# A change to a kernel

A Trainium2 kernel in Tile for eight cores. Each change is traced through the code before it is run; then its result is given, and at the end why.

## The inputs

From the reference program:

~~~python
D_MODEL = 1024
BATCH = 1
SEQ = 512
DEPTH = 2
GRID_W = 64
CTX_LEN = 256
EPS = 1e-6
N_HEADS = 8
N_KV_HEADS = 2
GQA_GROUP = N_HEADS // N_KV_HEADS
HEAD_DIM = 64
AXIS_DIM = HEAD_DIM // 2
ATT_W = N_HEADS * HEAD_DIM
KV_W = N_KV_HEADS * HEAD_DIM
ATT_SCALE = HEAD_DIM ** -0.5
ROPE_THETA = 10000.0
Q_BLOCK = 128
SC_W = 512
CONV_K = 3
HY_W = 512
HY_ORDER = 2
HY_BANDS = 16
HY_EMB = 1 + 2 * HY_BANDS
HY_FH = 64
HY_FAST_DECAY = 0.3
HY_SLOW_DECAY = 1.5
HY_DECAY_TARGET = 1e-2
PEER_HEADS = 8
PEER_NKEYS = 128
PEER_N = PEER_NKEYS * PEER_NKEYS
PEER_DK = 128
PEER_TOPK = 16
PEER_CHUNK = 128
Q0 = 0
K0 = Q0 + ATT_W
V0 = K0 + KV_W
SC0 = V0 + KV_W
HY0 = SC0 + 3 * SC_W
GT0 = HY0 + (HY_ORDER + 1) * HY_W
IN_W = GT0 + 3 * D_MODEL
kernel_name = 'hybrid_attn_conv_hyena_peer_dit'
~~~

## The kernel

This version passes the check below. Parts that the changes do not touch are left out, as marked.

~~~python
import math
import numpy as np
import concourse.bass as bass
from concourse import mybir
F32 = mybir.dt.float32
F16 = mybir.dt.float16
BF16 = mybir.dt.bfloat16
I32 = mybir.dt.int32
AF = mybir.ActivationFunctionType
OP = mybir.AluOpType
AX = mybir.AxisListType
RG = [list(range(8))]
EPS = 1e-6
ALL = ("core_a", "core_b", "hbm")
Q0, K0, V0, SC0, HY0, GT0 = 0, 512, 640, 768, 2304, 3840
def input_shard_spec():
    return {
        "w_mod": (None, None, ALL),
        "b_mod": (None, ALL),
        "peer_u": (None, ALL, None),
        "peer_v": (None, ALL, None),
        "hy_decay": (None, None, ALL),
        "hy_bias": (None, None, ALL),
        "sc_conv_w": (None, None, ALL),
    }
def _dft(L):
    t = np.arange(L)[:, None].astype(np.float64)
    f = (np.arange(L)[None, :] + 0.5) * (2 * np.pi / (2 * L))
    c, s = np.cos(t * f), -np.sin(t * f)
    tc_n = L // 128
    fw = np.stack([c, s], 1).reshape(tc_n, 128, 2, L).transpose(1, 0, 2, 3)
    iv = np.stack([c.T, s.T], 1).reshape(tc_n, 128, 2, L).transpose(1, 0, 2, 3)
    return np.ascontiguousarray(fw).astype(np.float16), np.ascontiguousarray(iv).astype(np.float16)
def _ztab(L):
    t = np.linspace(0.0, 1.0, L, dtype=np.float32)[:, None]
    w = (2.0 * math.pi * np.arange(L, dtype=np.float32)[:, None] / L).astype(np.float32)
    b = np.linspace(1e-4, 15, 16, dtype=np.float32)[None, :]
    z = np.concatenate([t, np.cos(b * w), -np.sin(b * w)], -1)
    return np.ascontiguousarray(z.T).astype(np.float32)
def _rope():
    inv = 10000.0 ** (-np.arange(0, 32, 2, dtype=np.float64) / 32)
    pos = np.arange(512)
    out = np.zeros((512, 2, 64))
    for half, p in enumerate((pos // 64, pos % 64)):
        ang = p[:, None] * inv[None, :]
        for k in range(2):
            s = slice(half * 32 + k * 16, half * 32 + k * 16 + 16)
            out[:, 0, s] = np.cos(ang)
            out[:, 1, s] = np.sin(ang) * (-1 if k == 0 else 1)
    return np.ascontiguousarray(out.reshape(4, 128, 128).transpose(1, 0, 2)).astype(np.float32)
def kernel(tc, ins, outs):
    nc = tc.nc
    out_ap = outs[0]
    pid = nc.sync.partition_id()
    V, S, G, T = nc.vector, nc.scalar, nc.gpsimd, nc.tensor
    def exch(dst, src, **kw):
        with tc.collective(replica_groups=RG, shared_outs=[dst], sems=1) as cc:
            (sem,) = cc.sems
            inc = cc.remote_dma_broadcast_einops(dst, src, remote_sem=sem, **kw)
            cc.wait_inc(sem, inc, acquire=[dst])
    from contextlib import ExitStack
    es = ExitStack()
    perm = es.enter_context(tc.tile_pool(name="perm", bufs=1))
    psum = es.enter_context(tc.tile_pool(name="psum", bufs=1, space=bass.MemoryType.PSUM))
    def ps(shape, dt=F32, bufs=8):
        return psum.tile(shape, dt, tag="ps", bufs=bufs, name="ps", padded_shape=None)
    def rsqrt_ip(pool, x, shape, tag):
        y = pool.tile(shape, F32, name=tag + "y", tag=tag + "y")
        t = pool.tile(shape, F32, name=tag + "t", tag=tag + "t")
        y, t = y[:], t[:]
        V.tensor_scalar(out=y.bitcast(I32), in0=x.bitcast(I32), scalar1=-0.5, scalar2=float(0x5F3759DF),
                        op0=OP.mult, op1=OP.add)
        for it in range(2):
            V.tensor_tensor(out=t, in0=y, in1=y, op=OP.mult)
            V.scalar_tensor_tensor(out=t, in0=t, scalar=-0.5, in1=x, op0=OP.mult, op1=OP.mult)
            V.scalar_tensor_tensor(out=y if it < 1 else x, in0=t, scalar=1.5, in1=y, op0=OP.add, op1=OP.mult)
    ident = perm.tile([128, 128], F32, name="ident")
    G.memset(ident[:], 0.0)
    G.affine_select(out=ident[:], in_=ident[:], compare_op=OP.not_equal, fill=1.0, base=0,
                    pattern=[[-1, 128]], channel_multiplier=1)
    identb = perm.tile([128, 128], BF16, name="identb")
    V.tensor_copy(identb[:], ident[:])
    identh = perm.tile([128, 128], F16, name="identh")
    V.tensor_copy(identh[:], ident[:])
    onesf = perm.tile([128, 128], F32, name="onesf")
    V.memset(onesf[:], 1.0)
    onesb = perm.tile([128, 128], BF16, name="onesb")
    V.memset(onesb[:], 1.0)
    rows = perm.tile([60, 128], BF16, name="rows")
    V.memset(rows[:], 0.0)
    G.dma_start(rows[40:52, :], ins["b_mod"].rearrange("l (k p) -> (l k) p", p=128))
    for i, nm in enumerate(("hy_b1", "hy_f1", "hy_b2", "hy_f2")):
        G.dma_start(rows[52 + 2 * i:54 + 2 * i, 0:64], ins[nm][:, :])
    G.dma_start(rows[0:16, :], ins["g_norm1"].rearrange("l (k p) -> (l k) p", p=128))
    G.dma_start(rows[16:32, :], ins["g_norm2"].rearrange("l (k p) -> (l k) p", p=128))
    G.dma_start(rows[32:40, :], ins["g_final"].rearrange("(k p) -> k p", p=128))
    iota128 = perm.tile([96, 128], I32, name="iota128")
    iotaX = perm.tile([128, 128, 8], F16, name="iotaX")
    vecs = perm.tile([128, 60], F32, name="vecs")
    w_in_t, wst = {}, {}
    def load_w_in(l):
        t = perm.tile([128, 8, 1024], BF16, tag="w_in", name="w_in")
        w = ins["w_in"]
        cols = [(Q0 + pid * 64, 64), (K0 + (pid // 4) * 64, 64), (V0 + (pid // 4) * 64, 64),
                (HY0 + pid * 64, 64), (HY0 + 512 + pid * 64, 64),
                (SC0 + 1024 + pid * 64, 64), (HY0 + 1024 + pid * 64, 64),
                (SC0 + 512 + pid * 64, 64), (SC0 + pid * 64, 64),
                (GT0 + pid * 128, 128), (GT0 + 1024 + pid * 128, 128), (GT0 + 2048 + pid * 128, 128)]
        o = 0
        for off, n in cols:
            nc.sync.dma_start(t[:, :, o:o + n],
                              w[l, :, bass.ds(off, n)].rearrange("(k p) n -> p k n", p=128))
            o += n
        w_in_t[l] = t
    def load_wbr(l):
        t = perm.tile([128, 3, 4, 1024], BF16, tag="wbr", name="wbr")
        for i, br in enumerate(("w_br_att", "w_br_sc", "w_br_hy")):
            nc.sync.dma_start(t[:, i], ins[br][l].rearrange("(p q) d -> p q d", q=4))
        return t
    def load_rows(name, l, tag, dst=None):
        if dst is None:
            dst = perm.tile([128, 8, 1024], BF16, tag=tag, name=tag + "r")
        for i in range(2):
            nc.sync.dma_start(dst[:, 4 * i:4 * i + 4, :],
                              ins[name][l, 512 * i:512 * i + 512, :].rearrange("(k p) d -> p k d", p=128))
        return dst
    modT = [perm.tile([128, 48, 2], F32, name=f"modT{l}") for l in range(2)]
    boot = perm.tile([128, 16384], BF16, tag="uT", name="boot")
    wm0 = boot[:, 0:6144].rearrange("p (k n) -> p k n", k=8)
    xt = boot[:, 6144:12288].rearrange("p (j n) -> p j n", j=6)
    filt0 = tc.tile_pool(name="filt0", bufs=1)
    fp0 = filt0.__enter__()
    zt = fp0.tile([33, 768], F32, name="zt")
    S.dma_start(zt[:], nc.inline_tensor(np.concatenate([_ztab(512), _ztab(256)], 1), name="zt")[:, :])
    w12b = fp0.tile([64, 2, 2, 64], BF16, name="w12b")
    S.dma_start(w12b[0:33, :, 0], ins["hy_w1"].rearrange("l k n -> k l n"))
    S.dma_start(w12b[:, :, 1], ins["hy_w2"].rearrange("l k n -> k l n"))
    tt = np.concatenate([np.linspace(0.0, 1.0, L, dtype=np.float32).reshape(-1, 128) for L in (512, 256)], 0).T
    tneg = fp0.tile([128, 6], F32, name="tneg")
    S.dma_start(tneg[:], nc.inline_tensor(np.ascontiguousarray(-tt), name="tneg")[:, :])
    decb = fp0.tile([128, 2, 2, 64], BF16, name="decb")
    S.dma_start(decb[:], ins["hy_decay"][:, :, :].partition_broadcast(128))
    hbias = perm.tile([128, 2, 2, 64], BF16, name="hbias")
    S.dma_start(hbias[:], ins["hy_bias"][:, :, :].partition_broadcast(128))
    w3b = fp0.tile([64, 2, 256], BF16, name="w3b")
    crow = perm.tile([16, 128], BF16, name="crow")
    nc.sync.dma_start(crow[0:8, :], ins["c"].rearrange("o (k p) -> (o k) p", p=128))
    nc.sync.dma_start(crow[8:16, :], ins["c_ctx"].rearrange("(k p) -> k p", p=128))
    for l in range(2):
        nc.sync.dma_start(w3b[:, l].rearrange("p (o n) -> p o n", o=4),
                          ins["hy_w3"][l].rearrange("k (o n) -> k o n", o=4)[:, :, bass.ds(pid * 64, 64)])
    for i in range(2):
        nc.sync.dma_start(wm0[:, 4 * i:4 * i + 4],
                          ins["w_mod"][0, 512 * i:512 * i + 512].rearrange("(k p) n -> p k n", p=128))
    nc.sync.dma_start(xt[:, 0:4], ins["x"][0].rearrange("(j p) d -> p j d", p=128))
    nc.sync.dma_start(xt[:, 4:6], ins["ctx"][0].rearrange("(j p) d -> p j d", p=128))
    cT = perm.tile([128, 8, 4], F16, name="cT")
    th = perm.tile([16, 128], F32, name="th")
    S.activation(th[:], crow[:], AF.Tanh, scale=0.5)
    sil = perm.tile([16, 128], F32, name="sil")
    V.tensor_scalar(out=sil[:], in0=th[:], scalar1=1.0, scalar2=0.5, op0=OP.add, op1=OP.mult)
    V.tensor_tensor(out=sil[:], in0=sil[:], in1=crow[:], op=OP.mult)
    cp = ps([128, 16])
    T.transpose(cp[:], sil[:], ident[0:16, 0:16])
    cpv = cp[:].rearrange("p (c k) -> p k c", c=2)
    V.tensor_copy(cT[:, :, 0:2], cpv)
    V.tensor_tensor(out=cT[:, :, 2:4], in0=cpv, in1=cT[:, :, 0:2], op=OP.subtract)
    def modulation(l, wm):
        mown = perm.tile([128, 6, 2], F32, name=f"mown{l}")
        mall = perm.tile([128, 8, 12], F32, name=f"mall{l}")
        mps = ps([128, 6, 4])
        for j in range(6):
            for k in range(8):
                T.matmul(mps[:, j, :], lhsT=wm[:, k, j * 128:(j + 1) * 128], rhs=cT[:, k, :],
                         start=(k == 0), stop=(k == 7))
        V.tensor_tensor(out=mown[:], in0=mps[:, :, 0:2],
                        in1=vecs[:, 40 + 6 * l:46 + 6 * l].unsqueeze(2).to_broadcast([128, 6, 2]), op=OP.add)
        V.tensor_tensor(out=mown[:], in0=mown[:], in1=mps[:, :, 2:4], op=OP.add)
        exch(mall[:], mown[:].rearrange("p j c -> p (j c)"), repeat="R p f -> S p R f")
        return mall
    def modulation_end(l, mall):
        m = modT[l]
        V.tensor_copy(m[:].rearrange("p (r j) c -> p r (j c)", r=8), mall[:])
        for base, row in ((8, 8 * l), (32, 16 + 8 * l)):
            sl = m[:, base:base + 8, :]
            V.tensor_scalar(out=sl, in0=sl, scalar1=1.0, scalar2=None, op0=OP.add)
            V.tensor_tensor(out=sl, in0=sl, in1=vecs[:, row:row + 8].unsqueeze(2).to_broadcast([128, 8, 2]),
                            op=OP.mult)
    vecp = ps([128, 60], BF16)
    T.transpose(vecp[:], rows[:], identb[0:60, 0:60])
    V.tensor_copy(vecs[:], vecp[:])
    SH1, SC1, GT1, SH2, SC2, GT2 = 0, 8, 16, 24, 32, 40
    def expand(pool, l, base, n, name, t=None):
        if t is None:
            t = pool.tile([128, 8, 96], F32, name=name, tag=name)
        V.tensor_copy(t[:, :, 0:64], modT[l][:, base:base + 8, 0:1].to_broadcast([128, 8, 64]))
        if n == 96:
            V.tensor_copy(t[:, :, 64:96], modT[l][:, base:base + 8, 1:2].to_broadcast([128, 8, 32]))
        return t
    w12f = fp0.tile([64, 2, 2, 64], F32, name="w12f")
    V.tensor_copy(w12f[0:33, :, 0], w12b[0:33, :, 0])
    V.tensor_copy(w12f[:, :, 1], w12b[:, :, 1])
    w3f = fp0.tile([64, 2, 256], F32, name="w3f")
    V.tensor_copy(w3f[:], w3b[:])
    ff = fp0.tile([64, 4], F32, name="ff")
    for i in range(2):
        V.tensor_scalar(out=ff[:, 2 * i:2 * i + 2], in0=vecs[0:64, 54 + 4 * i:56 + 4 * i], scalar1=1.0 / (2 * math.pi),
                        scalar2=None, op0=OP.mult)
    adec = fp0.tile([128, 2, 2, 64], F32, name="adec")
    S.activation(adec[:], decb[:], AF.Abs)
    filt = {}
    def filter_taps(l):
        segs = [(0, 512), (512, 256)] if l == 0 else [(0, 512)]
        W = 768 if l == 0 else 512
        nt = W // 128
        cur, kk = zt, 33
        M = 12582912.0
        for st in range(2):
            u = fp0.tile([64, 768], F32, name="u", tag="u")
            for o, L in segs:
                pz = ps([64, L])
                T.matmul(pz[:], lhsT=w12f[0:kk, l, st], rhs=cur[0:kk, o:o + L], start=True, stop=True)
                V.tensor_scalar(out=u[:, o:o + L], in0=pz[:], scalar1=vecs[0:64, 52 + 4 * st + l:53 + 4 * st + l],
                                scalar2=ff[:, 2 * st + l:2 * st + l + 1], op0=OP.add, op1=OP.mult)
            kq = fp0.tile([64, 768], F32, name="kq", tag="kq")
            V.tensor_scalar(out=kq[:, 0:W], in0=u[:, 0:W], scalar1=M, scalar2=None, op0=OP.add)
            V.scalar_tensor_tensor(out=u[:, 0:W], in0=kq[:, 0:W], scalar=M, in1=u[:, 0:W],
                                   op0=OP.subtract, op1=OP.subtract)
            hs = fp0.tile([64, 768], F32, name="hs", tag="hs", bufs=2)
            S.activation(hs[:, 0:W], u[:, 0:W], AF.Sin, scale=-6.283185)
            cur, kk = hs, 64
            yield
        hm = fp0.tile([128, 6, 2, 2, 64], F32, name="hm", tag="u")
        for t in range(nt):
            ph = ps([128, 256])
            T.matmul(ph[:], lhsT=cur[:, t * 128:(t + 1) * 128], rhs=w3f[:, l], start=True, stop=True)
            win = fp0.tile([128, 2, 64], F32, name="win", tag="win", bufs=2)
            S.activation(win[:], adec[:, l], AF.Exp, scale=tneg[:, t:t + 1])
            V.tensor_tensor(out=hm[:, t], in0=ph[:].rearrange("p (o d c) -> p o d c", o=2, d=2),
                            in1=win[:].unsqueeze(2).to_broadcast([128, 2, 2, 64]), op=OP.mult)
            if t % 2:
                yield
        habs = fp0.tile([128, 6, 256], F32, name="habs", tag="kq")
        S.activation(habs[:, 0:nt], hm[:, 0:nt].rearrange("p t o d c -> p t (o d c)"), AF.Abs)
        for o, L in segs:
            t0, n = o // 128, L // 128
            pn = ps([128, 256])
            for t in range(n):
                T.matmul(pn[:], lhsT=onesf[:], rhs=habs[:, t0 + t], start=(t == 0), stop=(t == n - 1))
            rn = rns[(l, L)].rearrange("p (o c) -> p o c", o=2)
            pnv = pn[:].rearrange("p (o d c) -> p o d c", o=2, d=2)
            V.tensor_copy(rn, pnv[:, :, 0, :])
            V.tensor_tensor(out=rn, in0=rn, in1=pnv[:, :, 1, :], op=OP.add)
            V.reciprocal(rn, rn)
            V.memset(hm[0:1, t0, :, 1, :], 0.0)
            for i, op in enumerate((OP.add, OP.subtract)):
                V.tensor_tensor(out=abs_[(l, L)][:, i].rearrange("p t (o c) -> p t o c", o=2),
                                in0=hm[:, t0:t0 + n, :, 0, :], in1=hm[:, t0:t0 + n, :, 1, :], op=op)
            yield
    def filter_dft(l, L, fw):
        nt = L // 128
        K = perm.tile([128, nt, 3, 2, 64], F32, name=f"K{l}_{L}")
        filt[(l, L)] = K
        rn = rns[(l, L)].unsqueeze(1).to_broadcast([128, 2, 128])
        bias = hbias[:, l].rearrange("p o c -> p (o c)").unsqueeze(1).to_broadcast([128, 2, 128])
        for f2 in range(nt // 2):
            pk = ps([128, 2, 2, 128])
# ... lines 268 to 276 left out
            V.tensor_tensor(out=Kf[:, :, 0], in0=Kf[:, :, 0], in1=bias, op=OP.add)
            S.activation(Kf[:, :, 2], Kf[:, :, 1], AF.Copy, scale=-1.0)
            yield
        filt_done[l].add(L)
    xT = perm.tile([128, 8, 96], F32, name="xT")
    def rstd_of(pool, src, n, mid=None):
        sq = pool.tile([128, 8, 96], BF16, name="sq", tag="sq")
        S.activation(sq[:, :, 0:n], src, AF.Square)
        if mid is not None:
            mid()
        pr = ps([128, 96])
        for k in range(8):
            T.matmul(pr[:, 0:n], lhsT=onesb[:], rhs=sq[:, k, 0:n], start=(k == 0), stop=(k == 7))
        r = pool.tile([128, 96], F32, name="rs", tag="rs")
        V.tensor_scalar(out=r[:, 0:n], in0=pr[:, 0:n], scalar1=1.0 / 1024, scalar2=EPS, op0=OP.mult, op1=OP.add)
        rsqrt_ip(pool, r[:, 0:n], [128, n], "rq")
        return r
    def mix(l, apo, ap, hall, hlo, dft):
        nown = 96 if l == 0 else 64
        wi = w_in_t[l]
        seqs = [("L", 512, 0, 64, 1)] + ([("C", 256, 64, 96, 0)] if l == 0 else [])
        ysend = apo.tile([64, 8, 3, nown], F16, name="ysend", tag="ysend")
        gsend = apo.tile([128, 8, 3, nown], F16, name="gsend", tag="gsend")
        cwr = ap.tile([8, 128], BF16, name="cwr", tag="cwr")
        V.memset(cwr[:], 0.0)
        hw, hb, sw = ins["hy_conv_w"], ins["hy_conv_b"], ins["sc_conv_w"]
        nc.sync.dma_start(cwr[0:3, 0:64], hw[l, :, bass.ds(pid * 64, 64)])
        nc.sync.dma_start(cwr[0:3, 64:128], hw[l, :, bass.ds(512 + pid * 64, 64)])
        nc.sync.dma_start(cwr[3:4, 0:64], hb[l:l + 1, bass.ds(pid * 64, 64)])
        nc.sync.dma_start(cwr[3:4, 64:128], hb[l:l + 1, bass.ds(512 + pid * 64, 64)])
        nc.sync.dma_start(cwr[4:7, 0:64], sw[l])
        nc.sync.dma_start(cwr[4:7, 64:128], hw[l, :, bass.ds(1024 + pid * 64, 64)])
        nc.sync.dma_start(cwr[7:8, 64:128], hb[l:l + 1, bass.ds(1024 + pid * 64, 64)])
        gain = ap.tile([128, 2, 64], BF16, name="gain", tag="gain")
        G.dma_start(gain[:, 0, :], ins["q_gain"][l].partition_broadcast(128))
        G.dma_start(gain[:, 1, :], ins["k_gain"][l].partition_broadcast(128))
        rope = ap.tile([128, 4, 2, 64], F32, name="rope", tag="rope")
        G.dma_start(rope[:].rearrange("p a b c -> p a (b c)"), nc.inline_tensor(_rope(), name=f"rope{l}")[:, :, :])
        qkr = ap.tile([128, 4, 2, 64], F32, name="qkr", tag="qkr")
        vv = ap.tile([128, 6, 64], F16, name="vv", tag="vv")
        ssq = ap.tile([128, 6, 2], F32, name="ssq", tag="ssq")
        sqj = ap.tile([128, 6, 128], F32, name="sqj", tag="pT")
        raw = ap.tile([128, 6, 128], F32, name="raw", tag="raw")
# ... lines 320 to 338 left out
        qT = ap.tile([128 if split else 64, 768], F16, name="qT", tag=f"qT{l}")
        kT = ap.tile([128 if split else 64, 768], F16, name="kT", tag=f"kT{l}")
        klo = ap.tile([64, 768], F16, name="klo", tag="klo") if split else None
        def attn():
            S.activation(sqj[:], raw[:], AF.Square)
            V.reduce_sum(out=ssq[:].rearrange("p j q -> p (j q)"),
                         in_=sqj[:].rearrange("p j (q c) -> p (j q) c", q=2), axis=AX.X)
            rs = ap.tile([128, 6, 2], F32, name="rsqk", tag="rsqk")
            V.tensor_scalar(out=rs[:], in0=ssq[:], scalar1=1.0 / 64, scalar2=EPS, op0=OP.mult, op1=OP.add)
            rsqrt_ip(ap, rs[:].rearrange("p a b -> p (a b)"), [128, 12], "rq12")
            rawv = raw[:].rearrange("p j (q c) -> p (j q) c", q=2)
            V.tensor_tensor(out=rawv, in0=rawv,
                            in1=rs[:].rearrange("p j q -> p (j q)").unsqueeze(2).to_broadcast([128, 12, 64]), op=OP.mult)
            yield
            V.tensor_tensor(out=raw[:], in0=raw[:],
                            in1=gain[:].rearrange("p q c -> p (q c)").unsqueeze(1).to_broadcast([128, 6, 128]), op=OP.mult)
            rawq = raw[:].rearrange("p j (q c) -> p j q c", q=2)
            rt = ap.tile([128, 4, 2, 64], F32, name="rt", tag="pT")
            for qk in range(2):
                V.tensor_tensor(out=qkr[:, :, qk], in0=rawq[:, 0:4, qk], in1=rope[:, :, 0], op=OP.mult)
                for kk in range(2):
                    o = rt[:, :, qk].rearrange("p j (h k c) -> p j h k c", h=2, k=2)[:, :, :, kk, :]
                    i0 = rawq[:, 0:4, qk].rearrange("p j (h k c) -> p j h k c", h=2, k=2)[:, :, :, 1 - kk, :]
                    i1 = rope[:, :, 1].rearrange("p j (h k c) -> p j h k c", h=2, k=2)[:, :, :, kk, :]
                    V.tensor_tensor(out=o, in0=i0, in1=i1, op=OP.mult)
            V.tensor_tensor(out=qkr[:], in0=qkr[:], in1=rt[:], op=OP.add)
            yield
            for qk, dst in ((0, qT), (1, kT)):
                for g0, gn in ((0, 4), (4, 2)):
                    pt = ps([64, 512])
                    for j in range(g0, g0 + gn):
                        T.transpose(pt[:, (j - g0) * 128:(j - g0 + 1) * 128], qkr[:, j, qk] if j < 4 else rawq[:, j, qk], ident[:])
                    sl = slice(g0 * 128, (g0 + gn) * 128)
                    n = gn * 128
                    S.activation(dst[0:64, sl], pt[:, 0:n], AF.Copy)
                    if split:
                        if qk == 0:
                            V.tensor_tensor(out=dst[64:128, sl], in0=pt[:, 0:n], in1=dst[0:64, sl], op=OP.subtract)
                        else:
                            V.tensor_copy(dst[64:128, sl], dst[0:64, sl])
                            V.tensor_tensor(out=klo[:, sl], in0=pt[:, 0:n], in1=dst[0:64, sl], op=OP.subtract)
                    yield
            yield
            yield from attend([0, 1, 2, 3], [(0, 512), (512, 256)], [0, 1, 2, 3, 4, 5], ysend[:, :, 0, 0:64])
            if l == 0:
                yield from attend([4, 5], [(512, 256)], [4, 5], ysend[:, :, 0, 64:96])
        def attend(qtiles, kranges, ktiles, outs_):
            nk = sum(n for _, n in kranges)
            nq = len(qtiles) * 128
            pT = ap.tile([128, 6, 512], F16, name="pT", tag="pT", bufs=1)
            def scores(qt):
                sl = slice(qt * 128, qt * 128 + 128)
                pss = []
                mx = ap.tile([128, 4], F32, name="mx", tag="mx", bufs=3)
                for i, (k0, kn) in enumerate(kranges):
                    pp = ps([128, 512])
                    T.matmul(pp[:, 0:kn], lhsT=qT[:, sl], rhs=kT[:, k0:k0 + kn], start=True, stop=not split)
                    if split:
                        T.matmul(pp[:, 0:kn], lhsT=qT[0:64, sl], rhs=klo[:, k0:k0 + kn], start=False, stop=True)
                    V.reduce_max(out=mx[:, i:i + 1], in_=pp[:, 0:kn], axis=AX.X)
                    pss.append(pp)
                return pss, mx
            nxt = scores(qtiles[0])
            yield
            for qi, qt in enumerate(qtiles):
# ... lines 404 to 407 left out
                sm = ap.tile([128, 4], F32, name="sm", tag="sm", bufs=3)
                P = ap.tile([128, 768], F16, name="P", tag="P", bufs=2)
# ... lines 410 to 427 left out
            po = ps([64, 512])
            for i, kt in enumerate(ktiles):
                T.matmul(po[:, 0:nq], lhsT=vv[:, kt], rhs=pT[:, i, 0:nq], start=(i == 0), stop=(i == len(ktiles) - 1))
            S.activation(outs_, po[:, 0:nq].rearrange("p (s t) -> p s t", s=8), AF.Copy)
        pcw = ps([128, 8], BF16)
        T.transpose(pcw[:], cwr[:], identb[0:8, 0:8])
        cw = ap.tile([128, 8], F32, name="cw", tag="cw")
        V.tensor_copy(cw[:], pcw[:])
        def conv3(dst, src, w):
            S.activation(dst, src, AF.Identity, scale=cw[:, w + 1:w + 2], bias=cw[:, w + 3:w + 4])
            n = dst.shape[1]
            V.scalar_tensor_tensor(out=dst[:, 1:n], in0=src[:, 0:n - 1], scalar=cw[:, w:w + 1], in1=dst[:, 1:n],
                                   op0=OP.mult, op1=OP.add)
            V.scalar_tensor_tensor(out=dst[:, 0:n - 1], in0=src[:, 1:n], scalar=cw[:, w + 2:w + 3],
                                   in1=dst[:, 0:n - 1], op0=OP.mult, op1=OP.add)
        def convs(nm, N, t0, t1):
            nt = N // 128
            fw, iv = dft[N]
            def tl(shape, dt, name, bufs=1):
                return ap.tile(shape, dt, name=name + nm, tag=name + nm, bufs=bufs)
            def proj(c0):
                pp = ps([128, 512])
                for dc in range(8):
                    T.matmul(pp[:, 0:N], lhsT=wi[:, dc, c0:c0 + 128], rhs=hall[:, :, dc, t0:t1] if l else hall[:, dc, t0 * 8:t1 * 8],
                             start=(dc == 0), stop=(dc == 7))
                return pp
# ... lines 454 to 458 left out
            cg = tl([64, N], F32, "cg")
            S.activation(cg[:], p3[0:64, 0:N], AF.Copy)
            bg = tl([64, N], F32, "bg")
            S.activation(bg[:], p3[64:128, 0:N], AF.Copy)
            yield
            p2 = proj(320)
            s2 = tl([128, N], F32, "s2")
            V.tensor_tensor(out=s2[0:64, :], in0=p2[0:64, 0:N], in1=cg[:], op=OP.mult)
            S.activation(s2[64:128, :], p2[64:128, 0:N], AF.Copy)
            c2 = tl([128, N], F32, "c2")
            conv3(c2[:], s2[:], 4)
            yield
            V.tensor_tensor(out=ysend[:, :, 1, t0:t1], in0=c2[0:64, :].rearrange("p (s t) -> p s t", s=8),
                            in1=bg[:].rearrange("p (s t) -> p s t", s=8), op=OP.mult)
            for b in range(3):
                pg = proj(576 + 128 * b)
                S.activation(gsend[:, :, b, t0:t1], pg[:, 0:N].rearrange("p (s t) -> p s t", s=8), AF.Tanh, scale=0.5)
                yield
            gates_left.pop()
# ... lines 478 to 482 left out
            K = filt[(l, N)]
            ptv = ps([128, nt, 128])
            for t in range(nt):
                T.transpose(ptv[:, t], c1[:, t * 128:(t + 1) * 128], ident[:])
            nz = 2 if l == 0 else 1
            zin = tl([128, nt, 2, 64], F16, "zin", 2)
            S.activation(zin[:, :, 0], ptv[:, :, 0:64], AF.Copy)
            if nz == 2:
                V.tensor_tensor(out=zin[:, :, 1], in0=ptv[:, :, 0:64], in1=zin[:, :, 0], op=OP.subtract)
            x1 = tl([128, nt, 64], F32, "x1")
            S.activation(x1[:], ptv[:, :, 64:128], AF.Copy)
            yield
            for o in range(2):
                U = ps([128, nt, 2, 64])
# ... lines 497 to 505 left out
                Y = tl([128, nt, 2, 128], F16, "Y")
# ... lines 507 to 514 left out
                if o == 0:
# ... lines 516 to 524 left out
                    zin = tl([128, nt, 2, 64], F16, "zin", 2)
                    S.activation(zin[:, :, 0], z1[:], AF.Copy)
                    if nz == 2:
                        V.tensor_tensor(out=zin[:, :, 1], in0=z1[:], in1=zin[:, :, 0], op=OP.subtract)
                    yield
                else:
                    py = ps([128, 512])
                    for f in range(nt):
                        for ri in range(2):
                            T.matmul(py[:, 0:N], lhsT=Y[:, f, ri, :], rhs=iv[:, f, ri, :],
                                     start=(f == 0 and ri == 0), stop=(f == nt - 1 and ri == 1))
                    V.scalar_tensor_tensor(out=ysend[:, :, 2, t0:t1],
                                           in0=py[64:128, 0:N].rearrange("p (s t) -> p s t", s=8), scalar=1.0 / N,
                                           in1=c2[64:128, :].rearrange("p (s t) -> p s t", s=8),
                                           op0=OP.mult, op1=OP.mult)
        gr = apo.tile([128, 8, 3, nown], F16, name="gr", tag="gr")
        gates_left = list(seqs)
        gens = [convs(nm, N, t0, t1) for nm, N, t0, t1, _ in seqs] + [attn()] + fillers
        interleave(gens)
        return ysend, gr
    def merge(l, ap, ysend, gr):
        n = 96 if l == 0 else 64
        yr = ap.tile([128, 4, 3, n], F16, name="yr", tag="yr")
        exch(yr[:].rearrange("p q b t -> p q (b t)"), ysend[:].rearrange("p s b t -> p s (b t)"),
             rearrange="R (a q) S f -> S (R a) q f", sizes={"a": 16})
        wo = load_rows("w_out", l, "w_in")
        gt1 = expand(ap, l, GT1, n, "gt1x")
        ufill = load_u(l)
        take(ufill, 6)
        wbr = wbr_t[l]
        acc = ap.tile([128, 8, n], F32, name="macc", tag="macc")
        mm = ap.tile([128, 8, n], F16, name="mm", tag="mm")
        for br in range(3):
            pms = [ps([128, 4, n]) for _ in range(2)]
            for h in range(2):
                for d4 in range(4):
                    for b in range(4):
                        dc = h * 4 + d4
                        T.matmul(pms[h][:, d4], lhsT=wbr[:, br, b, dc * 128:(dc + 1) * 128], rhs=yr[:, b, br, :],
                                 start=(b == 0), stop=(b == 3))
            for h in range(2):
                sl = slice(h * 4, h * 4 + 4)
                gg = gr[:, sl, br, :]
                if br == 0:
                    V.scalar_tensor_tensor(out=acc[:, sl].rearrange("p k t -> p (k t)") if False else acc[:, sl],
                                           in0=gg, scalar=1.0, in1=pms[h][:], op0=OP.add, op1=OP.mult)
                else:
                    tmp = ap.tile([128, 4, n], F32, name="mtmp", tag="mtmp", bufs=2)
                    V.scalar_tensor_tensor(out=tmp[:], in0=gg, scalar=1.0, in1=pms[h][:], op0=OP.add, op1=OP.mult)
                    V.tensor_tensor(out=acc[:, sl] if br == 1 else mm[:, sl], in0=acc[:, sl], in1=tmp[:], op=OP.add)
        wq_t[l] = perm.tile([128, 12288], BF16, tag="wbr", name="wqt")
        load_rows("peer_wq", l, None, wq_t[l][:, 0:8192].rearrange("p (k n) -> p k n", k=8))
        pos = [ps([128, 4, n]) for _ in range(2)]
        for h in range(2):
            for d4 in range(4):
                for k in range(8):
                    dc = h * 4 + d4
                    T.matmul(pos[h][:, d4], lhsT=wo[:, k, dc * 128:(dc + 1) * 128], rhs=mm[:, k, :],
                             start=(k == 0), stop=(k == 7))
        for h in range(2):
            sl = slice(h * 4, h * 4 + 4)
            tmp = ap.tile([128, 4, n], F32, name="mtmp", tag="mtmp", bufs=2)
            V.scalar_tensor_tensor(out=tmp[:], in0=pos[h][:], scalar=0.5, in1=gt1[:, sl, 0:n],
                                   op0=OP.mult, op1=OP.mult)
            V.tensor_tensor(out=xT[:, sl, 0:n], in0=xT[:, sl, 0:n], in1=tmp[:], op=OP.add)
        return ufill
    def norm_mod(pool, l, sc, sh, n, name):
        nt_ = pool.tile([128, 3, 8, 96], F32, name="ntmp", tag="GT")
        a = expand(pool, l, sc, n, name + "a", nt_[:, 0])
        b = expand(pool, l, sh, n, name + "b", nt_[:, 1])
        t = nt_[:, 2]
        r = rstd_of(pool, xT[:, :, 0:n], n, lambda: V.tensor_tensor(
            out=t[:, :, 0:n], in0=xT[:, :, 0:n], in1=a[:, :, 0:n], op=OP.mult))
        V.tensor_tensor(out=t[:, :, 0:n], in0=t[:, :, 0:n], in1=r[:, 0:n].unsqueeze(1).to_broadcast([128, 8, n]),
                        op=OP.mult)
        h = pool.tile([128, 8, n], F16, name=name, tag=name)
        V.tensor_tensor(out=h[:], in0=t[:, :, 0:n], in1=b[:, :, 0:n], op=OP.add)
        return h
    uT_t, v_t = {}, {}
    def load_u(l):
        uT = perm.tile([128, 8, 2048], BF16, tag="uT", name="uT")
        uT_t[l] = uT
        def gen():
            for j in range(16):
                us = perm.tile([128, 1024], BF16, tag="ust", bufs=2, name="ust")
                nc.sync.dma_start(us[:], ins["peer_u"][l, j * 128:(j + 1) * 128, :])
                pt = ps([128, 8, 128], BF16)
                for dc in range(8):
                    T.transpose(pt[:, dc], us[:, dc * 128:(dc + 1) * 128], identb[:])
                if j % 2:
                    V.tensor_copy(uT[:, :, j * 128:(j + 1) * 128], pt[:])
                else:
                    S.activation(uT[:, :, j * 128:(j + 1) * 128], pt[:], AF.Copy)
                yield
        return gen()
    def load_v(l):
        v = perm.tile([128, 16, 1024], BF16, tag="vt", name="vt")
        for jj in range(4):
            nc.sync.dma_start(v[:, jj * 4:jj * 4 + 4, :],
                              ins["peer_v"][l, jj * 512:(jj + 1) * 512, :].rearrange("(j p) d -> p j d", p=128))
        v_t[l] = v
    def take(gen, k):
        for _ in range(k):
            next(gen, None)
    def interleave(gens):
        gens = list(gens)
        while gens:
            for g in list(gens):
                try:
                    next(g)
                except StopIteration:
                    gens.remove(g)
    def peer(l, ufill):
        n = 96 if l == 0 else 64
        hn = n // 4
        with tc.tile_pool(name=f"peer{l}", bufs=1) as pp:
            h2 = norm_mod(pp, l, SC2, SH2, n, "h2")
            hall = perm.tile([128, 8, 8, n], F16, tag="hall", name="hall")
# ... lines 643 to 648 left out
            pw = perm.tile([128, 8192], BF16, tag="w_in", name="pw")
            scr = pp.tile([128, 6144], F32, name="scr", tag="GT")
            sub = scr[:, 5504:6016].bitcast(BF16).rearrange("p (h q d) -> p h q d", h=8, q=2)
            nc.sync.dma_start(sub, ins["peer_subkeys"][l].rearrange("h p n d -> n h p d"))
            sbd = pw[:, 6144:8192].rearrange("p (h n) -> p h n", h=8)
            G.memset(sbd, 0.0)
            pst = ps([128, 8, 128], BF16)
            for h in range(8):
                T.transpose(pst[:, h], sub[:, h].rearrange("p a d -> p (a d)"), identb[:])
            V.tensor_copy(sbd[0:64, :, 0:128], pst[0:64])
            V.tensor_copy(sbd[64:128, :, 128:256], pst[64:128])
            qs = pp.tile([128, 8, n], F16, name="qs")
# ... lines 661 to 694 left out
            D = scr[0:n, 3072:3080]
# ... lines 696 to 733 left out
            sel = pp.tile([96, 3, 128], F16, name="sel")
# ... lines 735 to 743 left out
            ga = pp.tile([128, 16, 8, n], F16, name="ga")
            def astage():
                for j in range(16):
                    next(ufill, None)
                    for hf in range(2):
                        pa = ps([128, 4, n])
                        for dc in range(8):
                            T.matmul(pa[:], lhsT=uT[:, dc, j * 128:(j + 1) * 128],
                                     rhs=hall[:, hf * 4:hf * 4 + 4, dc, :], start=(dc == 0), stop=(dc == 7))
                        S.activation(ga[:, j, hf * 4:hf * 4 + 4], pa[:], AF.Gelu)
                        yield
            ag = astage()
            for _ in range(17 if l == 0 else 24):
                next(ag)
            S.activation(sg, sg, AF.Exp)
# ... lines 759 to 761 left out
            V.tensor_tensor(out=sel[0:n, 2].rearrange("p (h k) -> p h k", h=8), in0=sg,
                            in1=zz.unsqueeze(2).to_broadcast([n, 8, 16]), op=OP.mult)
            pse = ps([128, 3, 96], F16)
            for i in range(3):
                T.transpose(pse[:, i, 0:n], sel[0:n, i, :], identh[0:n, 0:n])
            selT = pp.tile([128, 3, 96], F16, name="selT")
            V.tensor_copy(selT[:, :, 0:n], pse[:, :, 0:n])
            GT = pp.tile([128, 4, 8, 16, hn], F16, name="GT", tag="GT")
            for c in range(4):
                Gs = pw[:, (c % 2) * 3072:(c % 2) * 3072 + 128 * hn].bitcast(F16).rearrange("p (i t) -> p i t", t=hn)
                for b in range(hn // 8):
                    t0 = c * hn + b * 8
                    ab0 = ((c * (hn // 8) + b) % 2) * 2048
                    A_ = wqt[:, 8192 + ab0:8192 + ab0 + 1024].bitcast(F16).rearrange("p (i t) -> p i t", t=8)
                    B_ = wqt[:, 8192 + ab0 + 1024:8192 + ab0 + 2048].bitcast(F16).rearrange("p (i t) -> p i t", t=8)
                    sc_ = lambda i: selT[:, i, t0:t0 + 8].unsqueeze(1).to_broadcast([128, 128, 8])
                    V.tensor_tensor(out=A_, in0=iotaX[:], in1=sc_(0), op=OP.is_equal)
                    V.tensor_tensor(out=B_, in0=iotaX[:], in1=sc_(1), op=OP.is_equal)
                    V.tensor_tensor(out=A_, in0=A_, in1=sc_(2), op=OP.mult)
                    for q in range(2):
                        pg = ps([128, 4, 128])
                        for t in range(4):
                            T.matmul(pg[:, t], lhsT=B_[:, :, q * 4 + t], rhs=A_[:, :, q * 4 + t], start=True, stop=True)
                        S.activation(Gs[:, :, b * 8 + q * 4:b * 8 + q * 4 + 4].rearrange("p i t -> p t i"), pg[:], AF.Copy)
                    next(ag, None)
                exch(GT[:, c].rearrange("p r j t -> p r (j t)"), Gs.rearrange("p (s j) t -> p s (j t)", s=8),
# ... lines 788 to 798 left out
            fsr = pp.tile([128, 4, 2, 8, 2, n], F16, name="fsr", tag="GT")
            def reduce_piece(p):
                pf = ps([128, 2, n])
                for r in range(8):
                    T.matmul(pf[:], lhsT=identh[:], rhs=fsr[:, p, 1, r], start=(r == 0), stop=(r == 7))
                sl = slice(p * 2, p * 2 + 2)
                tmp = pp.tile([128, 2, n], F32, name="ptmp", tag="ptmp", bufs=2)
                V.tensor_tensor(out=tmp[:], in0=pf[:], in1=gt2[:, sl, 0:n], op=OP.mult)
                V.tensor_tensor(out=xT[:, sl, 0:n], in0=xT[:, sl, 0:n], in1=tmp[:], op=OP.add)
            for p in range(4):
                fs, fr = fsr[:, p, 0], fsr[:, p, 1]
                for d2 in range(2):
                    dc = p * 2 + d2
                    for th in range(2):
# ... lines 813 to 816 left out
                        if th:
                            V.tensor_copy(fs[:, th * 4:th * 4 + 4, d2, :], po[:])
                        else:
                            S.activation(fs[:, th * 4:th * 4 + 4, d2, :], po[:], AF.Copy)
                exch(fr.rearrange("p r k t -> p r (k t)"), fs.rearrange("p s k t -> p s (k t)"),
                     rearrange="R p S f -> S p R f")
# ... lines 823 to 825 left out
    def dft_tiles(l):
        t = perm.tile([128, 16384], F16, tag="vt", name="dftt")
        res, o = {}, 6144
        for L in ((512, 256) if l == 0 else (512,)):
            a, b = _dft(L)
            n = L // 128 * 2 * L
            views = []
            for i, arr in enumerate((a, b)):
                nc.sync.dma_start(t[:, o:o + n], nc.inline_tensor(arr.reshape(128, n), name=f"dft{l}_{L}_{i}")[:, :])
                views.append(t[:, o:o + n].rearrange("p (a b c) -> p a b c", b=2, c=L))
                o += n
# ... lines 837 to 839 left out
    wbr_t, wq_t = {}, {}
    fillers = []
    tail = boot[:, 12288:16384]
    abs_, rns, o = {}, {}, 0
# ... lines 844 to 847 left out
        rns[key] = tail[:, o:o + 256].bitcast(F32)
        o += 256
    assert o <= 4096
    hall0 = perm.tile([128, 8, 768], F16, tag="hall", name="hall0")
    xo = perm.tile([128, 1024], BF16, name="xo", tag="ust", bufs=2)
    nc.sync.dma_start(xo[0:64, :], ins["x"][0, bass.ds(pid * 64, 64), :])
    nc.sync.dma_start(xo[64:96, :], ins["ctx"][0, bass.ds(pid * 32, 32), :])
    load_w_in(0)
    dft0, hlo0 = dft_tiles(0)
    wm1 = perm.tile([128, 12288], BF16, tag="wbr", name="wm1")[:, 0:6144].rearrange("p (k n) -> p k n", k=8)
    nc.sync.dma_start(wm1, ins["w_mod"][1].rearrange("(k p) n -> p k n", p=128))
    with tc.tile_pool(name="xin", bufs=1) as xp:
        taps0 = filter_taps(0)
        interleave([taps0])
        mall0 = modulation(0, wm0)
        G.iota(iota128[:], pattern=[[1, 128]], base=0, channel_multiplier=0)
        G.iota(iotaX[:], pattern=[[1, 128], [0, 8]], base=0, channel_multiplier=0,
               allow_small_or_imprecise_dtypes=True)
        xs = xp.tile([128, 6, 1024], F32, name="xs")
        ss = xp.tile([128, 6], F32, name="ss")
        for j in range(6):
            S.activation(xs[:, j], xt[:, j], AF.Square, accum_out=ss[:, j:j + 1])
        V.tensor_scalar(out=ss[:], in0=ss[:], scalar1=1.0 / 1024, scalar2=EPS, op0=OP.mult, op1=OP.add)
        rsqrt_ip(xp, ss[:], [128, 6], "rqx")
        for j in range(6):
            V.tensor_scalar(out=xs[:, j], in0=xt[:, j], scalar1=ss[:, j:j + 1], scalar2=None, op0=OP.mult)
        pxo = ps([128, 8, 96], BF16)
        for dc in range(8):
            T.transpose(pxo[:, dc], xo[0:96, dc * 128:(dc + 1) * 128], identb[0:96, 0:96])
        V.tensor_copy(xT[:], pxo[:])
        modulation_end(0, mall0)
        for dc in range(8):
            pl = ps([128, 512])
            if dc % 2 == 0:
                pc = ps([128, 512])
            for j in range(4):
                T.transpose(pl[:, j * 128:(j + 1) * 128], xs[:, j, dc * 128:(dc + 1) * 128], ident[:])
            c0 = (dc % 2) * 256
            for j in range(2):
                T.transpose(pc[:, c0 + j * 128:c0 + (j + 1) * 128], xs[:, 4 + j, dc * 128:(dc + 1) * 128], ident[:])
            tm = xp.tile([128, 768], F32, name="tm", tag="tm", bufs=2)
            for c, (pp_, a, b) in enumerate(((pl[:], 0, 512), (pc[:, c0:c0 + 256], 512, 768))):
                S.activation(tm[:, a:b], pp_, AF.Identity,
                             scale=modT[0][:, SC1 + dc, c:c + 1], bias=modT[0][:, SH1 + dc, c:c + 1])
            V.tensor_copy(hall0[:, dc, :], tm[:])
            V.tensor_tensor(out=hlo0[:, dc, :], in0=tm[:], in1=hall0[:, dc, :], op=OP.subtract)
        mall1 = modulation(1, wm1)
        modulation_end(1, mall1)
        wbr_t[0] = load_wbr(0)
        interleave([filter_taps(1)])
    filt0.__exit__(None, None, None)
    def layer(l, hall, hlo, dft):
        with tc.tile_pool(name=f"att{l}", bufs=1) as apo:
            with tc.tile_pool(name=f"mix{l}", bufs=1) as ap:
                fillers.clear()
                if l == 0:
                    fillers.extend([filter_dft(0, 512, dft[512][0]), filter_dft(0, 256, dft[256][0]),
                                filter_dft(1, 512, dft[512][0])])
                ys, gr = mix(l, apo, ap, hall, hlo, dft)
            with tc.tile_pool(name=f"mrg{l}", bufs=1) as ap:
                ufill = merge(l, ap, ys, gr)
        peer(l, ufill)
    layer(0, hall0, hlo0, dft0)
    dft1, _ = dft_tiles(1)
    with tc.tile_pool(name="nrm", bufs=1) as np1:
        h = norm_mod(np1, 1, SC1, SH1, 96, "h1")
        hall1 = perm.tile([128, 8, 8, 96], F16, tag="hall", name="hall")
# ... lines 915 to 917 left out
    with tc.tile_pool(name="fin", bufs=1) as fp:
        r = rstd_of(fp, xT[:, :, 0:64], 64)
        yo = fp.tile([128, 8, 64], F32, name="yo")
        V.tensor_tensor(out=yo[:], in0=xT[:, :, 0:64], in1=r[:, 0:64].unsqueeze(1).to_broadcast([128, 8, 64]), op=OP.mult)
        yb = fp.tile([128, 8, 64], BF16, name="yb")
        V.tensor_tensor(out=yb[:], in0=yo[:], in1=vecs[:, 32:40].unsqueeze(2).to_broadcast([128, 8, 64]), op=OP.mult)
        pt = ps([64, 8, 128], BF16)
        for dc in range(8):
            T.transpose(pt[:, dc], yb[:, dc], identb[:])
        yt = fp.tile([64, 1024], BF16, name="yt")
        V.tensor_copy(yt[:].rearrange("p (k f) -> p k f", k=8), pt[:])
        yall = fp.tile([64, 8, 1024], BF16, name="yall")
        exch(yall[:], yt[:], repeat="R p f -> S p R f")
        nc.sync.dma_start(out_ap.rearrange("(r p) f -> p r f", p=64) if len(out_ap.shape) == 2
                          else out_ap[0].rearrange("(r p) f -> p r f", p=64), yall[:])
    es.close()
~~~

## The check

Each version is built for the chip and then run in the instruction-level simulator with its race detector on. The run must end, and the outputs must be finite and agree with the reference within bounds. A version can fail by a data race, a semaphore race, a deadlock, NaN or inf, wrong values, a read of memory that it has not written, or a refusal by the build. The simulator fills memory that was never written with NaN and refuses most reads of bytes that still belong to an earlier tile. Tile gives a tile its slot at its first write; tiles of one tag take their slots in the order in which the code first writes them, while other ready work may be reordered; a deadlock over slots is found when the kernel is built.

## Change 1, to the kernel above

~~~diff
--- before.py
+++ after.py
@@ -86,14 +86,14 @@
     V.memset(onesf[:], 1.0)
     onesb = perm.tile([128, 128], BF16, name="onesb")
     V.memset(onesb[:], 1.0)
-    rows = perm.tile([60, 128], BF16, name="rows")
-    V.memset(rows[:], 0.0)
-    G.dma_start(rows[40:52, :], ins["b_mod"].rearrange("l (k p) -> (l k) p", p=128))
+    rows = perm.tile([52, 128], BF16, name="rows")
+    rowh = perm.tile([8, 64], BF16, name="rowh")
+    S.dma_start(rows[40:52, :], ins["b_mod"].rearrange("l (k p) -> (l k) p", p=128))
+    S.dma_start(rows[0:16, :], ins["g_norm1"].rearrange("l (k p) -> (l k) p", p=128))
+    S.dma_start(rows[16:32, :], ins["g_norm2"].rearrange("l (k p) -> (l k) p", p=128))
+    S.dma_start(rows[32:40, :], ins["g_final"].rearrange("(k p) -> k p", p=128))
     for i, nm in enumerate(("hy_b1", "hy_f1", "hy_b2", "hy_f2")):
-        G.dma_start(rows[52 + 2 * i:54 + 2 * i, 0:64], ins[nm][:, :])
-    G.dma_start(rows[0:16, :], ins["g_norm1"].rearrange("l (k p) -> (l k) p", p=128))
-    G.dma_start(rows[16:32, :], ins["g_norm2"].rearrange("l (k p) -> (l k) p", p=128))
-    G.dma_start(rows[32:40, :], ins["g_final"].rearrange("(k p) -> k p", p=128))
+        G.dma_start(rowh[2 * i:2 * i + 2, :], ins[nm][:, :])
     iota128 = perm.tile([96, 128], I32, name="iota128")
     iotaX = perm.tile([128, 128, 8], F16, name="iotaX")
     vecs = perm.tile([128, 60], F32, name="vecs")
@@ -146,14 +146,14 @@
     crow = perm.tile([16, 128], BF16, name="crow")
     nc.sync.dma_start(crow[0:8, :], ins["c"].rearrange("o (k p) -> (o k) p", p=128))
     nc.sync.dma_start(crow[8:16, :], ins["c_ctx"].rearrange("(k p) -> k p", p=128))
-    for l in range(2):
-        nc.sync.dma_start(w3b[:, l].rearrange("p (o n) -> p o n", o=4),
-                          ins["hy_w3"][l].rearrange("k (o n) -> k o n", o=4)[:, :, bass.ds(pid * 64, 64)])
     for i in range(2):
         nc.sync.dma_start(wm0[:, 4 * i:4 * i + 4],
                           ins["w_mod"][0, 512 * i:512 * i + 512].rearrange("(k p) n -> p k n", p=128))
     nc.sync.dma_start(xt[:, 0:4], ins["x"][0].rearrange("(j p) d -> p j d", p=128))
     nc.sync.dma_start(xt[:, 4:6], ins["ctx"][0].rearrange("(j p) d -> p j d", p=128))
+    for l in range(2):
+        nc.sync.dma_start(w3b[:, l].rearrange("p (o n) -> p o n", o=4),
+                          ins["hy_w3"][l].rearrange("k (o n) -> k o n", o=4)[:, :, bass.ds(pid * 64, 64)])
     cT = perm.tile([128, 8, 4], F16, name="cT")
     th = perm.tile([16, 128], F32, name="th")
     S.activation(th[:], crow[:], AF.Tanh, scale=0.5)
@@ -187,8 +187,11 @@
             V.tensor_tensor(out=sl, in0=sl, in1=vecs[:, row:row + 8].unsqueeze(2).to_broadcast([128, 8, 2]),
                             op=OP.mult)
     vecp = ps([128, 60], BF16)
-    T.transpose(vecp[:], rows[:], identb[0:60, 0:60])
-    V.tensor_copy(vecs[:], vecp[:])
+    T.transpose(vecp[:, 0:52], rows[:], identb[0:52, 0:52])
+    T.transpose(vecp[0:64, 52:60], rowh[:], identb[0:8, 0:8])
+    V.tensor_copy(vecs[:, 0:52], vecp[:, 0:52])
+    V.tensor_copy(vecs[0:64, 52:60], vecp[0:64, 52:60])
+    mall0 = modulation(0, wm0)
     SH1, SC1, GT1, SH2, SC2, GT2 = 0, 8, 16, 24, 32, 40
     def expand(pool, l, base, n, name, t=None):
         if t is None:
@@ -539,7 +542,7 @@
                                            op0=OP.mult, op1=OP.mult)
         gr = apo.tile([128, 8, 3, nown], F16, name="gr", tag="gr")
         gates_left = list(seqs)
-        gens = [convs(nm, N, t0, t1) for nm, N, t0, t1, _ in seqs] + [attn()] + fillers
+        gens = [attn()] + [convs(nm, N, t0, t1) for nm, N, t0, t1, _ in seqs] + fillers
         interleave(gens)
         return ysend, gr
     def merge(l, ap, ysend, gr):
@@ -857,44 +860,44 @@
     wm1 = perm.tile([128, 12288], BF16, tag="wbr", name="wm1")[:, 0:6144].rearrange("p (k n) -> p k n", k=8)
     nc.sync.dma_start(wm1, ins["w_mod"][1].rearrange("(k p) n -> p k n", p=128))
     with tc.tile_pool(name="xin", bufs=1) as xp:
-        taps0 = filter_taps(0)
-        interleave([taps0])
-        mall0 = modulation(0, wm0)
         G.iota(iota128[:], pattern=[[1, 128]], base=0, channel_multiplier=0)
         G.iota(iotaX[:], pattern=[[1, 128], [0, 8]], base=0, channel_multiplier=0,
                allow_small_or_imprecise_dtypes=True)
-        xs = xp.tile([128, 6, 1024], F32, name="xs")
         ss = xp.tile([128, 6], F32, name="ss")
         for j in range(6):
-            S.activation(xs[:, j], xt[:, j], AF.Square, accum_out=ss[:, j:j + 1])
+            junk = xp.tile([128, 1024], BF16, name="junk", tag="tm", bufs=2)
+            S.activation(junk[:], xt[:, j], AF.Square, accum_out=ss[:, j:j + 1])
         V.tensor_scalar(out=ss[:], in0=ss[:], scalar1=1.0 / 1024, scalar2=EPS, op0=OP.mult, op1=OP.add)
         rsqrt_ip(xp, ss[:], [128, 6], "rqx")
-        for j in range(6):
-            V.tensor_scalar(out=xs[:, j], in0=xt[:, j], scalar1=ss[:, j:j + 1], scalar2=None, op0=OP.mult)
+        rsx = xp.tile([128, 768], F32, name="rsx")
+        for j0, jn in ((0, 4), (4, 2)):
+            pr = ps([128, 512])
+            for j in range(jn):
+                T.matmul(pr[:, j * 128:(j + 1) * 128], lhsT=ss[:, j0 + j:j0 + j + 1].to_broadcast([128, 128]),
+                         rhs=ident[:], start=True, stop=True)
+            S.activation(rsx[:, j0 * 128:(j0 + jn) * 128], pr[:, 0:jn * 128], AF.Copy)
+        xs = xp.tile([128, 8, 768], F32, name="xs")
+        for dc in range(8):
+            pl = ps([128, 768], BF16)
+            for j in range(6):
+                T.transpose(pl[:, j * 128:(j + 1) * 128], xt[:, j, dc * 128:(dc + 1) * 128], identb[:])
+            V.tensor_tensor(out=xs[:, dc], in0=pl[:], in1=rsx[:], op=OP.mult)
         pxo = ps([128, 8, 96], BF16)
         for dc in range(8):
             T.transpose(pxo[:, dc], xo[0:96, dc * 128:(dc + 1) * 128], identb[0:96, 0:96])
-        V.tensor_copy(xT[:], pxo[:])
         modulation_end(0, mall0)
         for dc in range(8):
-            pl = ps([128, 512])
-            if dc % 2 == 0:
-                pc = ps([128, 512])
-            for j in range(4):
-                T.transpose(pl[:, j * 128:(j + 1) * 128], xs[:, j, dc * 128:(dc + 1) * 128], ident[:])
-            c0 = (dc % 2) * 256
-            for j in range(2):
-                T.transpose(pc[:, c0 + j * 128:c0 + (j + 1) * 128], xs[:, 4 + j, dc * 128:(dc + 1) * 128], ident[:])
             tm = xp.tile([128, 768], F32, name="tm", tag="tm", bufs=2)
-            for c, (pp_, a, b) in enumerate(((pl[:], 0, 512), (pc[:, c0:c0 + 256], 512, 768))):
-                S.activation(tm[:, a:b], pp_, AF.Identity,
+            for c, (a, b) in enumerate(((0, 512), (512, 768))):
+                S.activation(tm[:, a:b], xs[:, dc, a:b], AF.Identity,
                              scale=modT[0][:, SC1 + dc, c:c + 1], bias=modT[0][:, SH1 + dc, c:c + 1])
-            V.tensor_copy(hall0[:, dc, :], tm[:])
+            (G if dc % 2 else V).tensor_copy(hall0[:, dc, :], tm[:])
             V.tensor_tensor(out=hlo0[:, dc, :], in0=tm[:], in1=hall0[:, dc, :], op=OP.subtract)
+        V.tensor_copy(xT[:], pxo[:])
+        interleave([filter_taps(0), filter_taps(1)])
         mall1 = modulation(1, wm1)
         modulation_end(1, mall1)
         wbr_t[0] = load_wbr(0)
-        interleave([filter_taps(1)])
     filt0.__exit__(None, None, None)
     def layer(l, hall, hlo, dft):
         with tc.tile_pool(name=f"att{l}", bufs=1) as apo:
~~~

### Trace

1. Hunks in diff order.
 - `rows` shrinks to `[52, 128]`, its memset goes, and its DMAs move from `G` to `S`; new `rowh` is `[8, 64]` with `G` DMAs.
 - The `w3b` DMAs move behind those of `wm0` and `xt` on the sync queue.
 - `vecp` gets two transposes, and `vecs` two copies. `mall0 = modulation(0, wm0)` moves up.
 - In `mix`, `attn()` goes first in `gens`.
 - In `xin`: `junk` in tag "tm", a broadcast matmul into `rsx`, `xs` as `[128, 8, 768]`, bf16 transposes, a GpSimd copy for odd `dc`, a later `xT` copy, and `interleave([filter_taps(0), filter_taps(1)])`, touching tags "u", "kq", "hs", "win" of `fp0` and "ps".

2. Are all bytes of `rows` and `rowh` written without the memset? Rows 40:52, 0:16, 16:32 and 32:40 cover 0 to 51 over 128 columns. `rowh[2 * i:2 * i + 2, :]` for i = 0..3 covers 0 to 7 over 64 columns. A DMA on ScalarE's queue may not cast; the dtypes of the `g_norm` inputs are not printed, though `decb` and `w_mod` already land in BF16 through HWDGE queues. Nothing printed shows a cast.

3. Does `vecs` keep its layout? The second transpose takes `[8, 64]` to `vecp[0:64, 52:60]`, byte 104, a word boundary with an even count, so each bf16 element lands at its own address, as the Trainium skill's PSUM page requires. Column 52+2i+l equals the former row. Readers of columns 52 to 59 take `vecs[0:64, ...]`; `modulation` reads up to 51 on all partitions. Partitions 64 to 127 of columns 52:60 are never read in printed lines.

4. Moved `modulation(0, wm0)`: `cT` is written by the two copies above it, `wm0` by the sync DMAs, `vecs` just before. `mall0` is bound before `modulation_end(0, mall0)`. The moved `w3b` DMAs still precede `V.tensor_copy(w3f[:], w3b[:])`. These moves hold.

5. `attn()` first in `gens`: its own tags ("pT", "rsqk", "mx") are not shared with the printed `convs` tags, which carry `nm`. `raw` and `vv` are filled in left-out lines, and part of `attend` and `convs` is left out; the order among the others is unchanged. No printed line shows a break.

6. The `rsx` path. `lhsT` is `ss` column j0+j repeated over 128 columns and `rhs` is `ident`, so out[m, n] = ss[n] on every m. For (0, 4) the columns are 0:512, one 2 KiB bank; for (4, 2) they are 0:256 and only these are copied. Each matmul is its own group on disjoint columns. `pl` is 768 × 2 = 1536 bytes, one bank. Token j·128+p matches `rsx` column j·128+p. The multiply has one PSUM input and one SBUF input. `accum_out` stays F32. GpSimd's copy reads `tm` and writes `hall0`, both SBUF. `pxo` is read by the later `xT` copy with no "ps" tile between. Values agree with the former path.

7. Space while `xin` is open, in bytes.
 - `perm`: uT 32768, w_in 16384, wbr 24576, vt 32768, hall 12288, ust 4096; iotas 2560; identities and ones 1792; rows 256, rowh 128, vecs 240; modT 768; hbias 512, crow 256, cT 64; th and sil 1024; mown and mall 864; xT 3072; the three K 15360. Sum 149776.
 - `fp0`: zt 3072, w12b 512, tneg 24, decb 512, w3b 1024, w12f 1024, w3f 2048, ff 16, adec 1024, "u" 6144, "kq" 6144, "hs" 6144, "win" 1024. Sum 28712.
 - `xin`: xs 24576, ss 24, rq pair 48, tm 6144, rsx 3072. Sum 33864.
 - Total 212352. About 212,800 are usable (the skill says about 208 KiB), so about 450 remain; rounding small tiles up to 32 bytes takes about 96. It fits as printed, narrowly; left-out lines could add `perm` tiles.

8. `interleave([filter_taps(0), filter_taps(1)])`: each `next` runs one generator to its yield. Call them F0 (nt = 6) and F1 (nt = 4).
 Trip 1: F0 writes u, kq, hs; F1 writes u, kq, hs. "u" has one slot, but each `u` is last read by the `AF.Sin` activation before the yield, so it frees. "hs" then holds two tiles.
 Trip 2: F0's matmul reads its hs before its second hs is written, so that slot frees; F1 likewise. No trouble yet.

9. Trip 3: F0 runs `hm = fp0.tile([128, 6, 2, 2, 64], F32, name="hm", tag="u")`, t = 0 and 1, then yields at `if t % 2`. F1 creates its own `hm`, also tag "u" with one slot, and codes t = 0 and 1. Is F0's `hm` finished by then? No: F0 still has to write t = 2..5, then read it in `habs` and in the `abs_` lines. So F1's first write to `hm` cannot get the slot until those run.

10. Can the scheduler pull F0's t = 2..5 ahead? Other ready work may move, so the question is whether F0's t = 2 can become ready. It needs `win = fp0.tile([128, 2, 64], F32, name="win", tag="win", bufs=2)`. First writes of "win" go in code order: F0 t0, F0 t1, F1 t0, F1 t1, F0 t2. F0's first two are read by its `hm[:, t]` writes and free. F1 t0 and t1 then take both slots through the `AF.Exp` activation. Their only reader is `V.tensor_tensor(out=hm[:, t], ...)` of F1, which waits for the "u" slot. F0 t2 therefore gets no "win" slot.

11. The cycle: F0's `hm` is released only after F0 t = 2..5; F0 t = 2 needs a "win" slot; both "win" slots wait on F1's writes to `hm`; those wait for release of F0's `hm`. No reordering breaks it, since F1's "win" tiles come before F0 t2's in their tag. Before the change `interleave([taps0])` ran F0 to its end and `interleave([filter_taps(1)])` came later, so the two `hm` never overlapped. "kq" (`habs`) is not even reached.

12. Weighing: the layout, transposed-norm and moved-modulation edits hold on the printed lines, and the space total is narrow but fits. The slot cycle over "u" and "win" is certain on every schedule and is met when the kernel is built. The forecast is a deadlock.

Verdict before the run: it deadlocks (chance of passing: 4 in 100).

### Result

The version deadlocked.

~~~text
concourse.bass_interp.DeadlockException: Deadlock detected!
Tile wbr_613 (needed by I-614, InstDMACopy from kernel.py::118) is waiting for a slot of tag 'wbr' (without tag= or offset=, a tile's tag is its name) of pool 'perm' (bufs=1); all of that tag's slots are held by wm1_261.
Tile w_inr_1501 (needed by I-1502, InstDMACopy from kernel.py::124) is waiting for a slot of tag 'w_in' of pool 'perm' (bufs=1); all of that tag's slots are held by w_in_243.
Tile ust_1532 (needed by I-1533, InstDMACopy from kernel.py::613) is waiting for a slot of tag 'ust' (without tag= or offset=, a tile's tag is its name) of pool 'perm' (bufs=2); all of that tag's slots are held by ust_1508, ust_1520.
Tile vt_1886 (needed by I-1887, InstDMACopy from kernel.py::626) is waiting for a slot of tag 'vt' (without tag= or offset=, a tile's tag is its name) of pool 'perm' (bufs=1); all of that tag's slots are held by dftt_256.
Tile hm_475 (needed by I-480, InstTensorTensor from kernel.py::242) is waiting for a slot of tag 'u' of pool 'filt0' (bufs=1); all of that tag's slots are held by hm_464.
Tile win_488 (needed by I-489, InstActivation from kernel.py::241) is waiting for a slot of tag 'win' (without tag= or offset=, a tile's tag is its name) of pool 'filt0' (bufs=2); all of that tag's slots are held by win_478, win_483.
If the tiles on a line above must be live at the same time, raise bufs= for their tag or give some of them another tag.
Core 0, ins I-490, InstTensorTensor from kernel.py::242 deadlocked waiting for instruction I-489, InstActivation from kernel.py::241 to complete in instruction I-490
Core 0, ins I-494, InstActivation from kernel.py::241 deadlocked waiting for instruction I-489, InstActivation from kernel.py::241 to start in instruction I-494
Core 0, ins I-495, InstTensorTensor from kernel.py::242 deadlocked waiting for instruction I-494, InstActivation from kernel.py::241 to complete in instruction I-495
[cut]
~~~

## Trying a fix

Steps 9 to 11 found this cycle. `hm_475` (I-480, tag 'u') waits on `hm_464`, F0's; `win_488` (I-489) is F0's t = 2 window, kept out by F1's `win_478` and `win_483`. The 'wbr', 'w_in', 'ust' and 'vt' lines are later tiles held up behind it.

~~~diff
--- before.py
+++ after.py
@@ -895,5 +895,6 @@
             V.tensor_tensor(out=hlo0[:, dc, :], in0=tm[:], in1=hall0[:, dc, :], op=OP.subtract)
         V.tensor_copy(xT[:], pxo[:])
-        interleave([filter_taps(0), filter_taps(1)])
+        interleave([filter_taps(0)])
+        interleave([filter_taps(1)])
         mall1 = modulation(1, wm1)
         modulation_end(1, mall1)
~~~

F0 now codes all its windows and its `habs` before F1's first `u`, so no slot of "u", "win" or "kq" waits on a later tile. A separate "win" tag alone would leave F1's `habs` ahead of F0's in "kq", another cycle. No space is added, so step 7's narrow margin stays. The risks left are what the deadlock hid: the `rsx` values and `attn()` first in `gens`, over left-out lines. Chance of passing: 82 in 100.

The patched version passed the check.

The pass confirms that separate calls remove the slot cycle, and shows for the check that nothing hidden behind it fails; the patched version was not run on a chip. The patch cures the fault. It gives up the alternation of the two `filter_taps` generators, but keeps both ahead of `modulation(1, wm1)`. No run tested the `rsx` or `attn()` hunks alone, nor the case of a separate "win" tag, which is argued from the printed lines only.

## Why change 1 failed

The deciding rule is Tile's: a tile gets its slot at its first write, and tiles of one tag are first written in code order, so other ready work may move but not a tag's own sequence. Before the change, `interleave([taps0])` ran the first generator to its end, and `interleave([filter_taps(1)])` came after it, so a tile of the second chain could wait for a slot of the first, but no tile of the first waited on one of the second.

On a chip. The build stops while the instructions are being ordered, so no program exists and nothing reaches a chip.

The trace in hindsight. The forecast was right, and steps 9 to 11 decided it.

Recounted, the sums of step 7 agree with the printed lines: `iota128` takes 512 bytes and `iotaX` 128 × 8 × 2 = 2048, which is 2560, and two `mall` tiles of 384 each and two `mown` tiles of 48 each give 864. Its total still rests on left-out lines, as the step says. Step 4 calls both writes of `cT` copies, but the second is a subtraction; its conclusion stands.

Steps 2 and 5 also rest on unprinted input dtypes and left-out lines. The pass of the patched version, which keeps those hunks, settles for the check only the doubts on space, `rows`, `rsx` and the `attn()` order.

To carry over. When generators that share a pool are interleaved instead of run one after the other, check for each tag whether a tile stays live across a `yield`, and whether another tag's slots can be taken by tiles that wait on it.
